# A change to a kernel

A Trainium2 kernel in Tile for eight cores. Each change is traced through the code before it is run; then its result is given, and at the end why.

## The inputs

From the reference program:

~~~python
D_MODEL = 1024
BATCH = 1
SEQ = 256
DEPTH = 2
N_EVEN = (DEPTH + 1) // 2
N_ODD = DEPTH // 2
EPS = 1e-6
ROPE_THETA = 500000.0
Q_BLOCK = 128
MOBA_HEADS = 8
MOBA_HEAD_DIM = 64
MOBA_ROT = MOBA_HEAD_DIM // 4
MOBA_BLOCK = 256
MOBA_TOPK = 3
RET_HEADS = 8
RET_DK = 64
RET_DV = 128
RET_CHUNK = 128
RET_THETA = 10000.0
MOBA_W = MOBA_HEADS * MOBA_HEAD_DIM
RET_QK_W = RET_HEADS * RET_DK
RET_V_W = RET_HEADS * RET_DV
EVEN_IN = 3 * MOBA_W + 2 * RET_QK_W + 2 * RET_V_W
EVEN_OUT = MOBA_W + RET_V_W
MLA_HEADS = 16
MLA_NOPE = 64
MLA_ROPE = 32
MLA_V = 64
MLA_Q_RANK = 512
MLA_KV_RANK = 256
MLA_DOWN = MLA_Q_RANK + MLA_KV_RANK + MLA_ROPE
PEER_HEADS = 8
PEER_NKEYS = 128
PEER_EXPERTS = PEER_NKEYS * PEER_NKEYS
PEER_DKEY = 128
PEER_TOPK = 16
PEER_CHUNK = 128
kernel_name = "hybrid_moba_retnet_mla_peer"
_drawn_inputs = setup_float32
def setup_float32(seed: int = 0) -> dict:
    key = jax.random.key(0)
    ks = jax.random.split(key, 17)
    f32 = jnp.float32
    def nrm(k, shape, scale):
        return jax.random.normal(k, shape, f32) * scale
    def gain(k, shape):
        return 1.0 + 0.02 * jax.random.normal(k, shape, f32)
    return {
        "x": nrm(ks[0], (BATCH, SEQ, D_MODEL), 1.0),
        "attn_norm": gain(ks[1], (DEPTH, D_MODEL)),
        "ffn_norm": gain(ks[2], (DEPTH, D_MODEL)),
        "ev_w_in": nrm(ks[3], (N_EVEN, D_MODEL, EVEN_IN), D_MODEL ** -0.5),
        "ev_ret_gn": gain(ks[4], (N_EVEN, RET_V_W)),
        "ev_w_o": nrm(ks[5], (N_EVEN, EVEN_OUT, D_MODEL), EVEN_OUT ** -0.5),
        "od_w_down": nrm(ks[6], (N_ODD, D_MODEL, MLA_DOWN), D_MODEL ** -0.5),
        "od_q_norm": gain(ks[7], (N_ODD, MLA_Q_RANK)),
        "od_w_uq": nrm(ks[8], (N_ODD, MLA_Q_RANK, MLA_HEADS * (MLA_NOPE + MLA_ROPE)), MLA_Q_RANK ** -0.5),
        "od_kv_norm": gain(ks[9], (N_ODD, MLA_KV_RANK)),
        "od_w_ukv": nrm(ks[10], (N_ODD, MLA_KV_RANK, MLA_HEADS * (MLA_NOPE + MLA_V)), MLA_KV_RANK ** -0.5),
        "od_w_o": nrm(ks[11], (N_ODD, MLA_HEADS * MLA_V, D_MODEL), (MLA_HEADS * MLA_V) ** -0.5),
        "peer_wq": nrm(ks[12], (DEPTH, D_MODEL, PEER_HEADS * PEER_DKEY), D_MODEL ** -0.5),
        "peer_keys": nrm(ks[13], (DEPTH, PEER_HEADS, 2, PEER_NKEYS, PEER_DKEY // 2), (PEER_DKEY // 2) ** -0.5),
        "peer_u": nrm(ks[14], (DEPTH, PEER_EXPERTS, D_MODEL), D_MODEL ** -0.5),
        "peer_v": nrm(ks[15], (DEPTH, PEER_EXPERTS, D_MODEL), PEER_HEADS ** -0.5),
        "final_norm": gain(ks[16], (D_MODEL,)),
    }
def setup_float32(seed=0):
    import zlib
    import numpy as np
    out = dict(_drawn_inputs(seed))
    spreads = {}
    factors = {'od_q_norm': 6.715, 'od_kv_norm': 4.529, 'final_norm': 2.86}
    for name, (base, spread) in spreads.items():
        noise = np.random.default_rng([zlib.crc32(name.encode()), seed]).standard_normal(out[name].shape)
        drawn = base * np.exp(spread * noise) if base else spread * noise
        out[name] = __import__('jax').numpy.asarray(drawn.astype(out[name].dtype))
    for name, factor in factors.items():
        out[name] = (out[name] * factor).astype(out[name].dtype)
    return out
def setup_inputs():
    return {k: jnp.asarray(v).astype(jnp.bfloat16) for k, v in setup_float32(0).items()}
~~~

## The kernel

This version passes the check below. Parts that the changes do not touch are left out, as marked.

~~~python
import numpy as np
import ml_dtypes
import concourse.bass as bass
from concourse import mybir
from concourse.kernels.custom_comms.mesh import tile_mesh_einops_device
BF = mybir.dt.bfloat16
F32 = mybir.dt.float32
F16 = mybir.dt.float16
I32 = mybir.dt.int32
U16 = mybir.dt.uint16
OP = mybir.AluOpType
ACT = mybir.ActivationFunctionType
AX = mybir.AxisListType
G8 = [list(range(8))]
EPS = 1e-6
# ... lines 16 to 24 stand in the diff
        "od_w_uq": (None, None, e),
        "od_w_ukv": (None, None, e),
        "peer_u": (None, e, None),
        "peer_v": (None, e, None),
    }
def _bf(a):
    return np.ascontiguousarray(np.asarray(a, np.float32).astype(ml_dtypes.bfloat16))
def _rope(S, rot, theta):
    inv = 1.0 / (theta ** (np.arange(0, rot, 2, dtype=np.float64) / rot))
    ang = np.arange(S, dtype=np.float64)[None, :] * inv[:, None]
    return np.cos(ang), np.sin(ang)
def _consts():
    ident = np.eye(128)
    tri = np.where(np.arange(128)[None, :] <= np.arange(128)[:, None], 0.0, -1e30)
    iota = np.tile(np.arange(128.0)[None, :], (128, 1))
    r = np.arange(128)
    hm = (r[:, None] // 16 % 2 == np.arange(2)[None, :]) * 1.0
    sel = (r[:, None] % 16 == np.arange(16)[None, :]) * 1.0
# ... lines 43 to 58 left out
    cb = np.concatenate([ident, tri, iota, pm, hm, sel], 1)
    i7 = np.tile(np.arange(128, dtype=np.int32)[None, :], (128, 2)).view(np.float32)
    pos = np.tile(((NC - np.arange(NC)) * PB)[None, :], (128, 1))
    f = lambda a: np.asarray(a, np.float32)
    cf1 = np.concatenate([f(ident), f(pe), f(ce), f(se)], 1)
    cf2 = np.concatenate([i7, f(pos)], 1)
    cf3 = f(cm)
    dec = np.zeros((8, 128, 256))
    for h in range(8):
        lg = np.log(1.0 - 2.0 ** (-5.0 - h))
        d = np.arange(256)[None, :] - np.arange(128)[:, None]
        dec[h] = np.where(d >= 0, np.exp(lg * np.maximum(d, 0)), 0.0) * (64.0 ** -0.5)
    return _bf(cb), cf1, cf2, cf3, f(dec.reshape(1024, 256))
def kernel(tc, ins, outs):
    nc = tc.nc
    V, A, P, T, S = nc.vector, nc.scalar, nc.gpsimd, nc.tensor, nc.sync
    cbn, cf1n, cf2n, cf3n, decn = _consts()
    cbd, cf1d, cf2d, cf3d, decd = [nc.inline_tensor(np.ascontiguousarray(a), nm) for a, nm in
                                   ((cbn, "cb"), (cf1n, "cf1"), (cf2n, "cf2"), (cf3n, "cf3"), (decn, "dec"))]
    pid = S.partition_id()
    with tc.sbuf_pool(name="w", bufs=1) as wp, tc.sbuf_pool(name="act", bufs=1) as ap, \
            tc.sbuf_pool(name="rot", bufs=2) as rot, \
            tc.psum_pool(name="ps", bufs=6) as psp, tc.psum_pool(name="bg", bufs=2) as bgp, \
            tc.manual_schedule(engines={nc.tensor.engine, nc.vector.engine, nc.scalar.engine, nc.sync.engine}):
        def ps(shape, dt=F32, name="ps"):
            return psp.tile(shape, dt, name=name, tag="ps")
# ... lines 85 to 89 left out
        def a2a(dst, src):
            tile_mesh_einops_device(tc, dst, src, rearrange="R p S f -> S p R f", replica_groups=G8)
        x_sb = ap.tile([128, 2, 1024], BF, name="x_sb", tag="gs")
        for a in range(2):
            S.dma_start(out=x_sb[:, a], in_=ins["x"][0][a * 128:(a + 1) * 128, :])
        cb = wp.tile([128, cbn.shape[1]], BF, name="cbt")
        A.dma_start(out=cb[:], in_=cbd[:])
        ident, tri, iota, sumM = cb[:, 0:128], cb[:, 128:256], cb[:, 256:384], cb[:, 384:512]
        hpar, sel = cb[:, 512:514], cb[:, 514:530]
        gra = wp.tile([16, 128], BF, name="gra")
        A.dma_start(out=gra[:], in_=ins["attn_norm"].rearrange("a (b p) -> (a b) p", p=128))
        gr = wp.tile([31, 128], BF, name="gr")
        P.dma_start(out=gr[0:16, :], in_=ins["ffn_norm"].rearrange("a (b p) -> (a b) p", p=128))
        P.dma_start(out=gr[16:20, :], in_=ins["od_q_norm"].rearrange("a (b p) -> (a b) p", p=128))
        P.dma_start(out=gr[20:22, :], in_=ins["od_kv_norm"].rearrange("a (b p) -> (a b) p", p=128))
        P.dma_start(out=gr[22:30, :], in_=ins["final_norm"].rearrange("(b p) -> b p", p=128))
# ... lines 106 to 110 left out
        cf1 = wp.tile([128, cf1n.shape[1]], F32, name="cf1t", tag="cf1")
# ... lines 112 to 124 left out
        cf2 = wp.tile([128, cf2n.shape[1]], F32, name="cf2t")
        S.dma_start(out=cf2[:], in_=cf2d[:])
        wq0 = wp.tile([128, 8, 1024], BF, name="wq0", tag="W2")
# ... lines 128 to 133 left out
        S.dma_start(out=wq0[:, 0:6], in_=wqs[0][:, 0:6])
        i7, posc = cf2[:, 0:256].bitcast(I32), cf2[:, 256:256 + NC]
        wuq = wp.tile([128, 4, 2, 128], BF, name="wuq")
        wukv = wp.tile([128, 2, 256], BF, name="wukv")
        bufA = wp.tile([128, 8, 2048], BF, name="bufA")
        bufB = wp.tile([128, 16, 1024], BF, name="bufB")
        mhalf = wp.tile([128, 2], F32, name="mhalf")
        P.memset(mhalf[:], -0.5)
        epst = wp.tile([128, 1], F32, name="epst")
        P.memset(epst[:], EPS)
        onesD = wp.tile([128, 3, 128], BF, name="onesD")
        P.memset(onesD[:, 0, :], 1.0 / 1024)
        P.memset(onesD[:, 1, :], 1.0 / 512)
        P.memset(onesD[:, 2, :], 1.0 / 256)
        onesF = wp.tile([128, 128], F32, name="onesF")
        P.memset(onesF[:], 1.0)
        identH = wp.tile([128, 128], F16, name="identH")
        P.tensor_copy(identH[:], ident)
        iox = wp.tile([128, 128, 16], BF, name="iox")
        P.tensor_copy(iox[:], iota.unsqueeze(2).to_broadcast((128, 128, 16)))
        qbd = wp.tile([128, 2, 8, 2, 2, 16], BF, name="qbd")
        P.memset(qbd[:], 0.0)
        def warm(n):
            if n == 0:
                return
            t = ps([128, 256])
# ... lines 160 to 169 left out
        def keysT(kn, l):
            pk = ps([128, 8, 128], BF)
            for hh in range(8):
                T.transpose(pk[:, hh, :], kn[:, hh].rearrange("n h d -> n (h d)"), ident)
            kT = wp.tile([128, 8, 128], BF, name=f"kT{l}", tag="kT")
            V.tensor_copy(kT[:], pk[:])
            return kT
        def load_e(l, which, q, dst, dep=None):
            dma_after(dep, out=dst, in_=ins[which][l][q * 512:(q + 1) * 512, :].rearrange("(a p) d -> p a d", p=128))
        bq = lambda q: bufB[:, q * 4:(q + 1) * 4, :]
        def tr_unit(src, a, e, eng):
            tr_split(src, a, e, eng)()
        def tr_split(src, a, e, eng):
            pt = bgp.tile([128, 8, 128], BF, name="bgt", tag="bgt")
            for b in range(8):
                T.transpose(pt[:, b, :], src[:, a, b * 128:(b + 1) * 128], ident)
            dd = bufA[:, :, e * 128:(e + 1) * 128]
            return lambda: (A.copy if eng == "A" else V.tensor_copy)(dd, pt[:])
        ss = ap.tile([128, 2], F32, name="ss")
        junk = ap.tile([128, 2, 1024], BF, name="junk", tag="ag")
        for a in range(2):
            A.activation(junk[:, a], x_sb[:, a, :], ACT.Square, accum_out=ss[:, a:a + 1])
        pts = []
        warm(5)
        for a in range(2):
            pt = ps([128, 8, 128], BF)
# ... lines 196 to 198 left out
            if a == 0:
                pg = ps([128, 64], BF)
# ... lines 201 to 209 left out
        def rstd_x():
            V.tensor_scalar(ms[:], ss[:], 1.0 / 1024, EPS, OP.mult, OP.add)
            P.tensor_tensor(rs[:], ms[:], mhalf[:], OP.pow)
        xh = ap.tile([128, 2, 2, 8, 128], BF, name="xh", tag="ga")
        xf = ap.tile([128, 2, 8, 128], F32, name="xf", tag="gd")
        zsl = [slice(4 * z, 4 * z + 4) for z in range(2)]
        for z in range(2):
            for a in range(2):
                V.tensor_tensor(xf[:, a, zsl[z]], pts[a][:, zsl[z]], gc[:, 4 * z:4 * z + 4].unsqueeze(2).to_broadcast((128, 4, 128)), OP.mult)
                A.copy(xh[:, 0, a, zsl[z]], xf[:, a, zsl[z]])
            for a in range(2):
                (V if z == a else P).tensor_tensor(xh[:, 1, a, zsl[z]], xf[:, a, zsl[z]], xh[:, 0, a, zsl[z]], OP.subtract)
# ... lines 222 to 227 left out
        pqk = [ps([128, 256]) for _ in range(2)]
        qkf = ap.tile([128, 2, 256], F32, name="qkf", tag="qkf")
        def qkproj(j, b0, b1):
# ... lines 231 to 233 left out
            if b1 == 8:
                A.copy(qkf[:, j, :], pqk[j][:])
        qkproj(0, 0, 4)
        qkproj(1, 0, 4)
        prb = ps([128, 256])
# ... lines 239 to 242 left out
        V.tensor_tensor(cer[:], ce, prb[:], OP.mult)
        V.tensor_tensor(ser[:], se, prb[:], OP.mult)
# ... lines 245 to 248 left out
        def vproj(a, b0, b1):
            if b0 == 0:
                pv[a] = ps([128, 320])
# ... lines 252 to 254 left out
        def vev_a(a):
            A.activation(vbt[:, a, :], pv[a][:, 0:192], ACT.Copy, scale=rs[:, a:a + 1])
            A.activation(th[:, a, :], pv[a][:, 192:320], ACT.Tanh, scale=rsh[:, a:a + 1])
        def vev_v(a):
            gx = rot.tile([128, 128], F32, name="gx", tag="gx")
            V.tensor_scalar_mul(gx[:], pv[a][:, 192:320], rs[:, a:a + 1])
            V.scalar_tensor_tensor(sg[:, a, :], th[:, a, :], 1.0, gx[:], OP.add, OP.mult)
        t1 = ap.tile([128, 2, 256], F32, name="t1", tag="rot1")
        t2 = ap.tile([128, 2, 256], F32, name="t2", tag="rot2")
        qk = ap.tile([128, 2, 256], F32, name="qk", tag="ror")
        def rope_j(j):
            pp = ps([128, 256])
            T.matmul(pp[:], peF, qkf[:, j], start=True, stop=True)
            V.tensor_tensor(t1[:, j], qkf[:, j], cer[:], OP.mult)
            V.tensor_tensor(t2[:, j], pp[:], ser[:], OP.mult)
            V.tensor_tensor(qk[:, j], t1[:, j], t2[:, j], OP.add)
# ... lines 271 to 275 left out
        def att_scores(qT, kT):
            sc = ps([128, 384])
            T.matmul(sc[:, 0:128], qT[:, 0:128], kT[:, 0:128], start=True, stop=False)
            T.matmul(sc[:, 0:128], ident, tri, start=False, stop=True)
            T.matmul(sc[:, 128:256], qT[:, 128:256], kT[:, 0:128], start=True, stop=True)
            T.matmul(sc[:, 256:384], qT[:, 128:256], kT[:, 128:256], start=True, stop=False)
            T.matmul(sc[:, 256:384], ident, tri, start=False, stop=True)
            return sc
        ust = {}
        def att_max(sc, scale, nm):
            mx = rot.tile([128, 2], F32, name=nm + "mx", tag="atmx")
            V.reduce_max(mx[:, 0:1], sc[:, 0:128], axis=AX.X)
            V.reduce_max(mx[:, 1:2], sc[:, 128:384], axis=AX.X)
            nm_ = rot.tile([128, 2], F32, name=nm + "nmx", tag="atnmx")
            ust['nms'] = V.tensor_scalar_mul(nm_[:], mx[:], -scale)
            return nm_
        def att_exp(sc, nm_, scale, nm, dt):
            pb = ap.tile([128, 384], dt, name=nm + "pb", tag="atpb" if dt == F32 else "atpb" + nm)
            sm = rot.tile([128, 2], F32, name=nm + "sm", tag="atsm")
            A.activation(pb[:, 0:128], sc[:, 0:128], ACT.Exp, bias=nm_[:, 0:1], scale=scale, accum_out=sm[:, 0:1])
            A.activation(pb[:, 128:384], sc[:, 128:384], ACT.Exp, bias=nm_[:, 1:2], scale=scale, accum_out=sm[:, 1:2])
            return pb, sm
        def att_norm(pb, sm, nm, dt):
            ri = rot.tile([128, 2], F32, name=nm + "ri", tag="atri")
            V.reciprocal(ri[:], sm[:])
            V.tensor_scalar_mul(pb[:, 0:128], pb[:, 0:128], ri[:, 0:1])
            V.tensor_scalar_mul(pb[:, 128:384], pb[:, 128:384], ri[:, 1:2])
        def att_tr(pn, nm, dt, idn, eng):
            pt = ps([128, 384], dt)
            for z in range(3):
                T.transpose(pt[:, z * 128:(z + 1) * 128], pn[:, z * 128:(z + 1) * 128], idn)
            pT = ap.tile([128, 384], dt, name=nm + "pT", tag="atpT" if dt == F32 else "atpT" + nm)
            if eng == "A":
                A.copy(pT[:], pt[:])
# ... lines 310 to 312 left out
        sc = att_scores(qk[0:64, 0, :], qk[0:64, 1, :])
        prs = ps([128, 384])
# ... lines 315 to 317 left out
        nmx = att_max(sc, 0.125, "at")
        pb, sm = att_exp(sc, nmx, 0.125, "at", F32)
        vev_a(0)
        srT = ap.tile([128, 384], F32, name="srT", tag="srT")
        V.tensor_tensor(srT[:, 0:256], prs[:, 0:256], dec[:], OP.mult)
        V.tensor_tensor(srT[:, 256:384], prs[:, 256:384], dec[:, 0:128], OP.mult)
        att_norm(pb, sm, "at", F32)
        vev_v(0)
        vproj(1, 0, 6)
        pT = att_tr(pb, "at", F32, identF, "V")
        vproj(1, 6, 8)
        vev_a(1)
        A.preload_act_table(ACT.Sqrt)
        pr = ps([128, 2, 128])
# ... lines 332 to 342 left out
        A.activation(rr[:], mv[:, :, 1], ACT.Sqrt, bias=epst[:])
        T.transpose(pg[:, 16:47], gr[:], ident[0:31, 0:31])
        pao = ps([64, 256])
# ... lines 346 to 348 left out
        snd0 = ap.tile([128, 8, 128], BF, name="snd0", tag="gs")
        P.memset(snd0[64:128, :, 64:128], 0.0)
        v8 = lambda t: t.rearrange("p (s t) -> p s t", t=32)
        A.copy(snd0[0:64, :, 64:96], v8(pao[:]))
        bo = ap.tile([128, 2, 128], F32, name="bo", tag="hn")
        dr = ap.tile([128, 2, 128], F32, name="dr", tag="dg")
        for a in range(2):
            V.scalar_tensor_tensor(bo[:, a, :], pr[:, a, :], mv[:, a, 0:1], sg[:, a, :], OP.subtract, OP.mult)
        V.reciprocal(rr[:], rr[:])
# ... lines 358 to 362 left out
        V.tensor_tensor(snd0[0:64, :, 96:128], v8(pao[:]), snd0[0:64, :, 64:96], OP.subtract)
        v4_ = lambda t: t.rearrange("p (s t) -> p s t", t=32)
        for a in range(2):
            pbo = ps([128, 128])
            T.matmul(pbo[:], bo[:, a, :], dr[:, a, :], start=True, stop=True)
            sl = slice(4 * a, 4 * a + 4)
            A.activation(snd0[:, sl, 0:32], v4_(pbo[:]), ACT.Copy, scale=hgn[:])
            V.scalar_tensor_tensor(snd0[:, sl, 32:64], v4_(pbo[:]), hgn[:], snd0[:, sl, 0:32], OP.mult, OP.subtract)
        rcv0 = ap.tile([128, 8, 128], BF, name="rcv0", tag="gd")
        a2a(rcv0[:], snd0[:])
        warm(10)
        kT0 = keysT(kn0, 0)
        pxo = ps([128, 8, 32], BF)
# ... lines 376 to 379 left out
        def resid_w0(rcv):
            i_rcv = V.tensor_copy(rcv[64:128, 0:8:2, 64:128], rcv[0:64, 1:8:2, 64:128])
            dma_after(i_rcv, out=wq0[:, 6:8], in_=wqs[0][:, 6:8])
            load_e(0, "peer_u", 0, bq(0), i_rcv)
            pp = ps([128, 8, 64])
# ... lines 385 to 389 left out
            V.tensor_tensor(h[:], h[:], pp[:, :, 0:32], OP.add)
            V.tensor_tensor(h[:], h[:], pp[:, :, 32:64], OP.add)
        def resid_w1(rcv, wo1):
            pp = ps([128, 8, 32])
# ... lines 394 to 396 left out
            return V.tensor_tensor(h[:], h[:], pp[:], OP.add)
        hv = h[:].rearrange("p b (f t) -> p f b t", f=2)
        def resid_half(rcv, hf):
            pp = ps([128, 128])
            for r in range(8):
                T.matmul(pp[:], ident, rcv[:, r, :], start=(r == 0), stop=(r == 7))
            return V.tensor_tensor(hv[:, hf], hv[:, hf], pp[:].rearrange("p (b t) -> p b t", t=16), OP.add)
        def norm_stat(src, nb, gcol, oi, tg, nw=0, fill=None):
            sq = ap.tile([128, nb, 32], BF, name="sq" + tg, tag="sq" + tg)
            A.activation(sq[:], src[:], ACT.Square)
            hg = ap.tile([128, nb, 32], F32, name="hg" + tg, tag="hg" + tg)
            P.tensor_tensor(hg[:], src[:], gc[:, gcol:gcol + nb].unsqueeze(2).to_broadcast((128, nb, 32)), OP.mult)
            pm = ps([128, 32])
            for b in range(nb):
                T.matmul(pm[:], onesD[:, oi, :], sq[:, b, :], start=(b == 0), stop=(b == nb - 1))
            warm(nw)
            r = ap.tile([128, 32], F32, name="rstd" + tg, tag="rstd" + tg)
            A.activation(r[:], pm[:], ACT.Sqrt, bias=epst[:])
            V.reciprocal(r[:], r[:])
            if fill:
                fill()
            return hg, r[:].unsqueeze(1).to_broadcast((128, nb, 32))
        def norm_own(src, nb, gcol, oi, dst, tg="m"):
            hg, r = norm_stat(src, nb, gcol, oi, tg)
            V.tensor_tensor(dst, hg[:], r, OP.mult)
        def allgather(src, nf, nm, dt=BF):
            g = ap.tile([128, 8, nf], dt, name=nm, tag="ag")
            tile_mesh_einops_device(tc, g[:], src, repeat="R p f -> S p R f", replica_groups=G8)
            return g
        def peer(l, gcol, wq, keyT, on_ag, bg, order, on_gd, tail, bgl, vhook, fill=None):
            acts = {}
            def do(n):
                (acts.get(n) or bg[n])() if (n in acts or n in bg) else None
            hg, r = norm_stat(h, 8, gcol, 0, "m", 10, fill)
            hb = ap.tile([128, 8, 32], BF, name="hb", tag="hb")
            V.tensor_tensor(hb[:], hg[:], r, OP.mult)
            g = allgather(hb[:].rearrange("p b t -> p (b t)"), 256, f"pg{l}")
            g4 = g[:].rearrange("p r (b t) -> p r b t", t=32)
            hf = ap.tile([128, 8, 32], F32, name="hf", tag="hn")
            i_hf = V.tensor_tensor(hf[:], hg[:], r, OP.mult)
            hl = ap.tile([128, 8, 2, 32], BF, name="hl", tag="hl")
            A.copy(hl[:, :, 0, :], hb[:])
            V.tensor_tensor(hl[:, :, 1, :], hf[:], hb[:], OP.subtract)
            A.preload_act_table(ACT.Gelu)
            bgl()
            on_ag(i_hf)
            kT = keyT()
            pq = ps([128, 8, 2, 32])
            for hh in range(8):
                for b in range(8):
                    T.matmul(pq[:, hh], wq[:, b, hh * 128:(hh + 1) * 128], hl[:, b].rearrange("p x t -> p (x t)"), start=(b == 0), stop=(b == 7))
            qx = ap.tile([128, 2, 8, 32], BF, name="qx", tag="qh")
            qd = ap.tile([128, 8, 32], F32, name="qd", tag="qd")
# ... lines 450 to 472 stand in the diff
                    for j in range(4):
# ... lines 474 to 621 stand in the diff
                    im = V.tensor_tensor(gav[:, hf_, e:e + 4], gav[:, hf_, e:e + 4], gd[:, hf_].rearrange("p r i t -> p i r t")[:, e:e + 4], OP.mult)
                    if e == 0:
                        on_gd(hf_, im)
            for z in range(4):
# ... lines 626 to 632 stand in the diff
            for hf_ in range(2):
                if hf_ == 1 and l == 1:
                    mul(1)
                for gi, (m0, nm) in enumerate([(0, 4), (4, 4)] if hf_ == 0 else [(0, 4), (4, 2), (6, 1), (7, 1)]):
                    po = ps([128, nm, 128])
                    for e0, e1 in [(0, 16)]:
                        for m in range(m0, m0 + nm):
                            for e in range(e0, e1):
# ... lines 641 to 646 stand in the diff
                        mul(1)
                    dst = snds[hf_][:, :, m0:m0 + nm, :].rearrange("p s b t -> p b s t")
                    src = po[:].rearrange("p b (s t) -> p b s t", t=16)
                    if gi % 2 == 0 or hf_ == 0:
                        i = A.copy(dst, src)
                    else:
                        i = V.tensor_copy(dst, src)
                a2a(rcvt[:, hf_], snds[hf_][:].rearrange("p s b t -> p s (b t)"))
                rcvs.append(rcvt[:, hf_])
            return rcvs
        resid_w0(rcv0)
        ust["t"] = wp.tile([128, 12, 1024], BF, name="ust1", tag="W1")
        us = lambda z: ust["t"][:, z * 4:z * 4 + 4, :]
        usrc = [bq(0), bq(1), us(0), us(1)]
        u1src = [us(2), us(0), us(1), bq(0)]
        def on_ag0(i):
# ... lines 663 to 666 left out
        def trp(k, engs="A"):
            q = k // 2
            for a in range(2):
                aa = (k % 2) * 2 + a
                tr_unit(usrc[q], aa, q * 4 + aa, engs[a % len(engs)])
            if k in (1, 3):
                load_e(0, "peer_v", q, bq(q))
        bg0 = {"pre": lambda: trp(1, "AV"), "post": lambda: None}
        for k in range(2, 8):
            bg0[f"t{k}"] = lambda k=k: trp(k)
        def on_gd0(hf_, i):
            if hf_ == 0:
# ... lines 679 to 681 left out
                for hh in range(2):
                    dma_after(i, out=wuq[:, :, hh, 0:96], in_=ins["od_w_uq"][0].rearrange("(b p) c -> p b c", p=128)[:, :, hh * 96:(hh + 1) * 96])
                dma_after(i, out=wukv[:], in_=ins["od_w_ukv"][0].rearrange("(b p) c -> p b c", p=128))
                dma_after(i, out=tab[:, 0:256], in_=cf3d[:])
                dma_after(i, out=tab[:, 256:288], in_=cf3d[:, bass.ds(pid * 32, 32)])
                ust["kn1"] = load_keys(1, i)
                P.tensor_scalar(wdn[:, :, 800:816], wdn[:, :, 784:800], -1.0, None, OP.mult)
                P.tensor_copy(wdn[:, :, 816:832], wdn[:, :, 768:784])
                P.tensor_scalar(wuq[:, :, :, 96:112], wuq[:, :, :, 80:96], -1.0, None, OP.mult)
                P.tensor_copy(wuq[:, :, :, 112:128], wuq[:, :, :, 64:80])
                ust["wuk"] = wuk = wp.tile([128, 2, 2, 128], BF, name="wuk", tag="dec")
                P.memset(wuk[:], 0.0)
                P.tensor_copy(wuk[:, :, :, 0:64], wukv[:].rearrange("p b (h c) -> p b h c", h=2)[:, :, :, 0:64])
            else:
                for q in range(2):
                    load_e(1, "peer_u", q, u1src[q], i)
        def load_h(q, z, dep):
            dma_after(dep, out=u1src[q][:, 2 * z:2 * z + 2], in_=ins["peer_u"][1][q * 512 + z * 256:q * 512 + z * 256 + 256, :].rearrange("(a p) d -> p a d", p=128))
        def load_late(i):
# ... lines 701 to 707 stand in the diff
        def bgd(n, engs, sep=False):
            fs = []
            for i in range(n):
                q, a = bgs.pop(0)
                fs.append(tr_split(u1src[q], a, q * 4 + a, engs[i]))
            return fs if sep else lambda: [f() for f in fs]
        def bgt(n, engs="A"):
            for i in range(n):
                q, a = bgs.pop(0)
                tr_unit(u1src[q], a, q * 4 + a, engs[i % len(engs)])
        load_late(resid_half(rcvs[0], 0))
        wq1 = ust["wq1"]
        bgt(3, "VA")
        resid_half(rcvs[1], 1)
        wo1 = bufB[:, 8:16, :]
        hn = ap.tile([128, 8, 32], F16, name="hnm", tag="hn")
        hg, r = norm_stat(h, 8, 8, 0, "m", fill=lambda: bgt(2))
        V.tensor_tensor(hn[:], hg[:], r, OP.mult)
        pdc = ps([128, 7, 32])
# ... lines 727 to 734 left out
        P.memset(csn[0:64, 6, :], 0.0)
# ... lines 736 to 738 left out
        P.tensor_tensor(hg2[:], cf[:], gc[:, 32:38].unsqueeze(2).to_broadcast((128, 6, 32)), OP.mult)
        V.tensor_tensor(csn[64:128, 6, :], pdc[64:128, 6, :], tab[64:128, 256:288], OP.mult)
        bgt(1, "V")
        pm2 = ps([128, 2, 32])
# ... lines 743 to 745 left out
        A.activation(r2[:], pm2[:], ACT.Sqrt, bias=epst[:])
        V.reciprocal(r2[:], r2[:])
        bgt(2)
        V.tensor_tensor(csn[:, 0:4, :], hg2[:, 0:4], r2[:, 0].unsqueeze(1).to_broadcast((128, 4, 32)), OP.mult)
        i = V.tensor_tensor(csn[:, 4:6, :], hg2[:, 4:6], r2[:, 1].unsqueeze(1).to_broadcast((128, 2, 32)), OP.mult)
        A.preload_act_table(ACT.Exp)
# ... lines 752 to 754 left out
        bgt(2, "VA")
        bgt(1, "V")
        c4 = cg[:].rearrange("p r (b t) -> p r b t", t=32)
        qm = ap.tile([128, 2, 256], F16, name="qm", tag="ror")
        km = ap.tile([128, 2, 256], F16, name="km", tag="km")
        for hh in range(2):
            pkm = ps([128, 256])
            for b in range(2):
                T.matmul(pkm[:], wuk[:, b, hh], c4[:, :, 4 + b, :], start=(b == 0), stop=False)
            T.matmul(pkm[:], sumM, c4[:, :, 6, :], start=False, stop=True)
            A.copy(km[:, hh], pkm[:])
            pqm = ps([128, 256])
            for b in range(4):
                T.matmul(pqm[:], wuq[:, b, hh, :], c4[:, :, b, :], start=(b == 0), stop=(b == 3))
            V.tensor_tensor(qm[:, hh], pqm[:], tab[:, 0:256], OP.mult)
        ckc = ap.tile([128, 2, 256], F16, name="ckc", tag="sg")
        P.tensor_copy(ckc[:].rearrange("p b (r t) -> p r b t", t=32), c4[:, :, 4:6, :])
# ... lines 772 to 774 left out
        scs = [att_scores(qm[:, hh, :], km[:, hh, :]) for hh in range(2)]
        pvm = ps([128, 2, 2, 64])
# ... lines 777 to 779 left out
        fin = bgd(2, "VA")
        nms = [att_max(scs[hh], sct, f"m{hh}") for hh in range(2)]
        pbs = [att_exp(scs[hh], nms[hh], sct, f"m{hh}", F16) for hh in range(2)]
        A.copy(vm[:], pvm[:])
        load_h(3, 1, ust['nms'])
        for hh in range(2):
            att_norm(pbs[hh][0], pbs[hh][1], f"m{hh}", F16)
        pTs = [att_tr(pbs[hh][0], f"m{hh}", F16, identH[:], "VA"[hh]) for hh in range(2)]
        A.preload_act_table(ACT.Sqrt)
        for hh in range(2):
            pT = pTs[hh]
            po = ps([128, 256])
# ... lines 792 to 795 left out
            i = V.tensor_copy(oT[64 * hh:64 * hh + 64, :], po[64 * hh:64 * hh + 64, :])
        rcvo = ap.tile([128, 8, 32], F16, name="rcvo")
        a2a(rcvo[:], oT[:].rearrange("p (s t) -> p s t", t=32))
        dma_after(i, out=wq1[:, 4:8], in_=wqs[1][:, 4:8])
# ... lines 800 to 802 left out
        fin2 = bgd(2, "AV", True)
        def on_ag1(i):
# ... lines 805 to 807 left out
        def final_a(rcv, hf_):
# ... lines 809 to 812 left out
            V.tensor_tensor(hg[:], hv[:, hf_], gc[:, 38:46].unsqueeze(2).to_broadcast((128, 8, 16)), OP.mult)
            fhb[hf_] = (sq, hg)
        def final_b(hf_):
            sq, hg = fhb[hf_]
            pm = ps([16, 1])
            for b in range(8):
                T.matmul(pm[:], sq[:, b, :], onesD[:, 0, 0:1], start=(b == 0), stop=(b == 7))
            pf = [ps([16, n, 128], BF) for n in (5, 3)]
            for b in range(8):
                T.transpose(pf[b // 5][:, b % 5, :], hg[:, b, :], ident)
            r = ap.tile([16, 1], F32, name=f"rstdf{hf_}", tag="rstdm")
            A.activation(r[:], pm[:], ACT.Sqrt, bias=epst[0:16])
            V.reciprocal(r[:], r[:])
            fo = ap.tile([16, 8, 128], BF, name=f"fo{hf_}", tag="xo")
            V.tensor_scalar_mul(fo[:, 0:5], pf[0][:], r[:])
            A.activation(fo[:, 5:8], pf[1][:], ACT.Copy, scale=r[:])
            fhb[hf_] = fo
        def final_c(hf_):
            fg = wp.tile([16, 8, 1024], BF, name=f"fg{hf_}", tag=("W2", "W1")[hf_])
            tile_mesh_einops_device(tc, fg[:], fhb[hf_][:].rearrange("p b d -> p (b d)"), repeat="R p f -> S p R f", replica_groups=G8)
            S.dma_start(out=outs[0][0].rearrange("(r f p) d -> f p r d", p=16, f=2)[hf_], in_=fg[:])
        def tail1(gi, rcvt):
            if gi == 2:
                final_a(rcvt[:, 0], 0)
# ... lines 837 to 843 stand in the diff
        final_c(1)
~~~

## The check

Each version is built for the chip and then run in the instruction-level simulator with its race detector on. The run must end, and the outputs must be finite and agree with the reference within bounds. A version can fail by a data race, a semaphore race, a deadlock, NaN or inf, wrong values, a read of memory that it has not written, or a refusal by the build. The simulator fills memory that was never written with NaN and refuses most reads of bytes that still belong to an earlier tile. Tile gives a tile its slot at its first write; tiles of one tag take their slots in the order in which the code first writes them, while other ready work may be reordered; a deadlock over slots is found when the kernel is built. The race detector takes semaphore waits and drains, with what follows from them, as order. Queue order serves between TensorE's matmuls and transposes, except in the row-tile case below; on another engine it does not order a compute instruction's write after an earlier compute instruction's read, whatever the distance. It also counts as data races, when nothing orders them, two engines on one PSUM bank and 32-partition quadrant, reads included; two matmuls from different row tiles of one tiling mode into one bank and quadrant; and two Pool instructions in which different Q7 cores both read or both write the same 16 partitions, the cores being counted from each operand's start partition. A wait on an engine's compute instruction covers its earlier compute instructions. Most reads of SBUF or PSUM bytes last written under another tensor's name are refused, padding included.

## Change 1, to the kernel above

~~~diff
--- before.py
+++ after.py
@@ -16,9 +16,8 @@
 SEGS = [(0, 1, 16), (1, 4, 8), (4, 8, 3), (8, 16, 1)]
 NC = 60
 PB = 16384.0
-NA = 6
-ORD0 = "s0 ra0 c0 exp0 q1 t2 c1 t3 s1 rb0 c2 t4 p30 b00 b01 b02 c3 t5 c4 ra1 oh0 exp1 t6 c5 t7 rb1 m0 m1 c6 p31 m2 c7 b10 b11 m3 b12".split()
-ORD1 = "u0 s0 ra0 exp0 q1 v0 rb0 c1 s1 c2 p30 b00 b01 b02 c3 c4 oh0 ra1 exp1 c5 rb1 c6 c7 m0 m1 m2 m3 p31 b10 b11 b12".split()
+ORD0 = "s0 s1 ra0 ra1 c0 t2 c1 rc exp t3 rb c2 t4 c3 p3 b00 b01 b02 t5 c4 o00 o01 b10 b11 b12 t6 c5 o10 o11 t7 c6 m0 m1 m2 c7 m3".split()
+ORD1 = "a0 s0 ra0 u0 s1 ra1 u1 rc exp v0 v1 c2 rb c3 c4 a5 p3 b00 b01 b02 c5 o00 a6 o01 b10 b11 u6 v6 m0 m1 b12 m2 m3 c7".split()
 def input_shard_spec():
     e = ("core_a", "core_b", "hbm")
     return {
@@ -450,23 +449,20 @@
             psc = [None, None]
             def qcopy(f):
                 fs = slice(16 * f, 16 * f + 16)
-                if f == 0:
-                    A.copy(qx[:, 0, :, fs], pq[:, :, 0, fs])
+                A.copy(qx[:, 0, :, fs], pq[:, :, 0, fs])
                 V.tensor_tensor(qd[:, :, fs], pq[:, :, 0, fs], qx[:, 0, :, fs], OP.subtract)
                 V.tensor_tensor(qx[:, 1, :, fs], pq[:, :, 1, fs], qd[:, :, fs], OP.add)
                 for x in range(2):
                     for hh in range(2):
                         for p in range(2):
                             dd = qbd[64 * hh:64 * hh + 64, x, 4 * p:4 * p + 4, f, hh, :]
-                            src = qx[64 * p:64 * p + 64, x, hh::2, 16 * f:16 * f + 16]
-                            if f == 1:
-                                P.tensor_copy(dd, src)
-                            elif x == 0 and hh == 1:
-                                P.tensor_copy(dd, src)
+                            src = qx[64 * p:64 * p + 64, x, hh::2, fs]
+                            if f == 0 and x == 1:
+                                V.tensor_copy(dd, src)
                             elif hh == 0:
                                 A.copy(dd, src)
                             else:
-                                V.tensor_copy(dd, src)
+                                P.tensor_copy(dd, src)
             def scores(f):
                 psc[f] = ps([128, 2, 128])
                 for p in range(2):
@@ -474,148 +470,186 @@
                         for x in range(2):
                             T.matmul(psc[f][32 * j:32 * j + 32, p, :], qbd[:, x, 4 * p + j, f].rearrange("q h t -> q (h t)"), kT[:, 4 * p + j, :], start=(x == 0), stop=(x == 1), tile_position=(0, 32 * j))
             qcopy(0)
-            A.copy(qx[:, 0, :, 16:32], pq[:, :, 0, 16:32])
+            qcopy(1)
             do("pre")
-            acts["q1"] = lambda: qcopy(1)
             ga = ap.tile([128, 16, 256], BF, name="ga", tag="ga")
-            def u_chunk(e2):
-                pu = ps([128, 2, 256])
+            def u_mm(pu, e2, j):
+                e = e2 * 2 + j
+                for b in range(8):
+                    T.matmul(pu[:, j, :], bufA[:, b, e * 128:(e + 1) * 128], g4[:, :, b, :], start=(b == 0), stop=(b == 7))
+            def u_gelu(pu, e2):
+                A.activation(ga[:, e2 * 2:e2 * 2 + 2, :], pu[:], ACT.Gelu)
+            pus = {}
+            def uh(k):
+                pus[k] = ps([128, 2, 256])
+                u_mm(pus[k], k, 0)
+            def um(k):
+                if k not in pus:
+                    uh(k)
+                u_mm(pus[k], k, 1)
+            def uc(k):
+                um(k)
+                u_gelu(pus[k], k)
+            for k in range(8):
+                acts[f"a{k}"] = lambda k=k: uh(k)
+                acts[f"u{k}"] = lambda k=k: um(k)
+                acts[f"v{k}"] = lambda k=k: u_gelu(pus[k], k)
+                acts[f"c{k}"] = lambda k=k: uc(k)
+            def at(shape, dt, nm, tag=None):
+                return ap.tile(shape, dt, name=nm, tag=tag or nm)
+            st = {}
+            v16 = at([128, 2, 2, 16], F32, "v16")
+            top = at([128, 2, 16], F32, "top")
+            cand = at([128, 2, NC], F32, "cand")
+            pos2 = posc.unsqueeze(1).to_broadcast((128, 2, NC))
+            two = lambda t: t.to_broadcast((128, 2, NC))
+            def route_a(f):
+                sc = at([128, 2, 128], F32, f"sc{f}", ("rot1", "rot2")[f])
+                V.scalar_tensor_tensor(sc[:].rearrange("p a n -> p (a n)").bitcast(I32), psc[f][:].rearrange("p b n -> p (b n)").bitcast(I32), -128, i7, OP.bitwise_and, OP.bitwise_or)
                 for j in range(2):
-                    e = e2 * 2 + j
-                    for b in range(8):
-                        T.matmul(pu[:, j, :], bufA[:, b, e * 128:(e + 1) * 128], g4[:, :, b, :], start=(b == 0), stop=(b == 7))
-                return lambda: A.activation(ga[:, e2 * 2:e2 * 2 + 2, :], pu[:], ACT.Gelu)
-            for e2 in range(8):
-                acts[f"c{e2}"] = lambda e2=e2: u_chunk(e2)()
-            acts["u0"] = lambda: acts.update(v0=u_chunk(0))
-            st = [{}, {}]
-            def at(f, shape, dt, nm, tag=None):
-                t = ap.tile(shape, dt, name=f"{nm}{f}", tag=tag or f"{nm}{f}")
-                st[f][nm] = t
-                return t
-            def route_a(f):
-                sc = at(f, [128, 2, 128], F32, "sc", ("rot1", "rot2")[f])
-                V.scalar_tensor_tensor(sc[:].rearrange("p a n -> p (a n)").bitcast(I32), psc[f][:].rearrange("p b n -> p (b n)").bitcast(I32), -128, i7, OP.bitwise_and, OP.bitwise_or)
-                v16 = at(f, [128, 2, 16], F32, "v16")
+                    V.max(v16[:, f, j, 0:8], sc[:, j, :])
                 for j in range(2):
-                    V.max(v16[:, j, 0:8], sc[:, j, :])
+                    V.match_replace(sc[:, j, :], v16[:, f, j, 0:8], sc[:, j, :], -1e30)
                 for j in range(2):
-                    V.match_replace(sc[:, j, :], v16[:, j, 0:8], sc[:, j, :], -1e30)
-                for j in range(2):
-                    V.max(v16[:, j, 8:16], sc[:, j, :])
-                cand = at(f, [128, NC], F32, "cand")
-                code = at(f, [128, NC], F32, "code")
-                i1f = at(f, [128, 16], F32, "i1f")
-                i2f = at(f, [128, 16], F32, "i2f")
-                ix = at(f, [128, 2, 16], I32, "ix")
-                def outer(dst, s1, s2, eng):
-                    o = 0
-                    for a0, a1, nb in SEGS:
-                        na = a1 - a0
-                        n = na * nb
-                        eng.tensor_tensor(dst[:, o:o + n].rearrange("p (x y) -> p x y", y=nb),
-                                          s1[:, a0:a1].unsqueeze(2).to_broadcast((128, na, nb)),
-                                          s2[:, 0:nb].unsqueeze(1).to_broadcast((128, na, nb)), OP.add)
-                        o += n
-                outer(cand, v16[:, 0], v16[:, 1], V)
+                    V.max(v16[:, f, j, 8:16], sc[:, j, :])
+            def outer(dst, s1, s2, eng):
+                o = 0
+                for a0, a1, nb in SEGS:
+                    na = a1 - a0
+                    n = na * nb
+                    sh = (128, 2, na, nb)
+                    eng.tensor_tensor(dst[:, :, o:o + n].rearrange("p f (x y) -> p f x y", y=nb),
+                                      s1[:, :, a0:a1].unsqueeze(3).to_broadcast(sh), s2[:, :, 0:nb].unsqueeze(2).to_broadcast(sh), OP.add)
+                    o += n
+            def route_c():
+                outer(cand, v16[:, :, 0], v16[:, :, 1], V)
+                ix = at([128, 2, 2, 16], I32, "ix")
                 V.tensor_scalar(ix[:], v16[:].bitcast(I32), 127, None, OP.bitwise_and)
-                top = at(f, [128, 16], F32, "top")
-                V.max(top[:, 0:8], cand[:])
-                V.tensor_scalar_mul(i1f[:], ix[:, 0, :], 128.0)
-                V.tensor_copy(i2f[:], ix[:, 1, :])
-                dm = at(f, [128, NC], F32, "dm")
-                V.tensor_scalar(dm[:], cand[:], top[:, 0:1], None, OP.subtract)
+                for f in range(2):
+                    V.max(top[:, f, 0:8], cand[:, f])
+                i1f = at([128, 2, 16], F32, "i1f")
+                i2f = at([128, 2, 16], F32, "i2f")
+                V.tensor_scalar_mul(i1f[:], ix[:, :, 0, :], 128.0)
+                V.tensor_copy(i2f[:], ix[:, :, 1, :])
+                st["dm"] = dm = at([128, 2, NC], F32, "dm")
+                V.tensor_tensor(dm[:], cand[:], two(top[:, :, 0:1]), OP.subtract)
+                st["code"] = code = at([128, 2, NC], F32, "code")
                 outer(code, i1f, i2f, P)
-                P.tensor_tensor(code[:], code[:], posc, OP.add)
-            def do_exp(f):
-                th2 = at(f, [128, NC], F32, "th2")
-                A.activation(th2[:], st[f]["dm"][:], ACT.Tanh, scale=0.5)
-            def route_b(f):
-                cand, code, top, th2 = [st[f][n] for n in ("cand", "code", "top", "th2")]
-                c2_ = at(f, [128, NC], F32, "c2_")
-                V.match_replace(c2_[:], top[:, 0:8], cand[:], -1e30)
-                V.max(top[:, 8:16], c2_[:])
-                ex = at(f, [128, NC], BF, "ex")
+                P.tensor_tensor(code[:], code[:], pos2, OP.add)
+            def do_exp():
+                st["th2"] = th2 = at([128, 2, NC], F32, "th2")
+                A.activation(th2[:], st["dm"][:], ACT.Tanh, scale=0.5)
+            def route_b():
+                code, th2 = st["code"], st["th2"]
+                c2_ = at([128, 2, NC], F32, "c2_")
+                for f in range(2):
+                    V.match_replace(c2_[:, f], top[:, f, 0:8], cand[:, f], -1e30)
+                for f in range(2):
+                    V.max(top[:, f, 8:16], c2_[:, f])
+                ex = at([128, 2, NC], BF, "ex")
                 V.tensor_scalar(ex[:], th2[:], 1.0, None, OP.add)
-                gk = at(f, [128, NC], F32, "gk")
-                kk = at(f, [128, 2, NC], F32, "kk")
-                kt = at(f, [128, 2, 16], F32, "kt")
-                V.scalar_tensor_tensor(kk[:, 0], cand[:], top[:, 15:16], code[:], OP.is_ge, OP.mult)
-                V.tensor_tensor(gk[:], ex[:].bitcast(U16), posc, OP.add)
-                V.max(kt[:, 0, 0:8], kk[:, 0])
-                V.scalar_tensor_tensor(kk[:, 1], cand[:], top[:, 15:16], gk[:], OP.is_ge, OP.mult)
-                V.match_replace(kk[:, 0], kt[:, 0, 0:8], kk[:, 0], -1.0)
-                V.max(kt[:, 1, 0:8], kk[:, 1])
-                V.max(kt[:, 0, 8:16], kk[:, 0])
-                V.match_replace(kk[:, 1], kt[:, 1, 0:8], kk[:, 1], -1.0)
-                V.max(kt[:, 1, 8:16], kk[:, 1])
-                pk3 = at(f, [128, 3, 16], BF, "pk3")
-                ki = at(f, [128, 2, 16], I32, "ki")
-                ij = at(f, [128, 2, 16], I32, "ij")
-                gt = at(f, [128, 16], I32, "gt")
-                gv = at(f, [128, 16], F32, "gv")
-                zs = at(f, [128, 1], F32, "zs")
+                gk = at([128, 2, NC], F32, "gk", "dm")
+                kk = at([128, 2, 2, NC], F32, "kk")
+                kt = at([128, 2, 2, 16], F32, "kt")
+                V.tensor_tensor(c2_[:], cand[:], two(top[:, :, 15:16]), OP.is_ge)
+                V.tensor_tensor(gk[:], ex[:].bitcast(U16), pos2, OP.add)
+                V.tensor_tensor(kk[:, 0], c2_[:], code[:], OP.mult)
+                V.tensor_tensor(kk[:, 1], c2_[:], gk[:], OP.mult)
+                rows = [(c, f) for c in range(2) for f in range(2)]
+                for c, f in rows:
+                    V.max(kt[:, c, f, 0:8], kk[:, c, f])
+                for c, f in rows:
+                    V.match_replace(kk[:, c, f], kt[:, c, f, 0:8], kk[:, c, f], -1.0)
+                for c, f in rows:
+                    V.max(kt[:, c, f, 8:16], kk[:, c, f])
+                pk4 = at([128, 4, 2, 16], BF, "pk4")
+                ki = at([128, 2, 2, 16], I32, "ki")
+                ij = at([128, 3, 2, 16], I32, "ij")
+                gt = at([128, 2, 16], I32, "gt")
+                gv = at([128, 2, 16], F32, "gv")
+                zs = at([128, 2], F32, "zs")
+                vmk = at([128, 8, 2, 16], BF, "vmk")
+                p3 = ps([128, 8, 16])
+                st["r3"] = r3 = at([128, 4, 2, 16], BF, "r3")
+                def spread(c0, c1):
+                    n = 2 * (c1 - c0)
+                    cs = slice(2 * c0, 2 * c1)
+                    V.tensor_tensor(vmk[:, cs], pk4[:, c0:c1].rearrange("p c f k -> p (c f) k").unsqueeze(2).to_broadcast((128, n, 2, 16)),
+                                    hpar.unsqueeze(1).unsqueeze(3).to_broadcast((128, n, 2, 16)), OP.mult)
+                def turn(c0, c1):
+                    for c in range(2 * c0, 2 * c1):
+                        for j in range(4):
+                            sl = slice(32 * j, 32 * j + 32)
+                            T.matmul(p3[sl, c, :], vmk[sl, c].rearrange("p h k -> p (h k)"), sel[sl], start=True, stop=True, tile_position=(32 * j, 32 * j))
+                def back(c0, c1):
+                    V.tensor_copy(r3[:, c0:c1].rearrange("p c f t -> p (c f) t"), p3[:, 2 * c0:2 * c1])
                 V.tensor_copy(ki[:], kt[:])
-                V.tensor_scalar(ki[:], ki[:], 16383, None, OP.bitwise_and)
-                V.tensor_scalar(gt[:], ki[:, 1], 16, None, OP.logical_shift_left)
-                V.tensor_scalar(ij[:, 0], ki[:, 0], 7, None, OP.logical_shift_right)
+                V.tensor_scalar(ij[:, 0], ki[:, 0], 11, 7, OP.logical_shift_right, OP.bitwise_and)
+                V.tensor_scalar(ij[:, 1], ki[:, 0], 7, 15, OP.logical_shift_right, OP.bitwise_and)
+                V.tensor_scalar(ij[:, 2], ki[:, 0], 127, None, OP.bitwise_and)
+                V.tensor_scalar(gt[:], ki[:, 1], 16383, 16, OP.bitwise_and, OP.logical_shift_left)
+                V.tensor_copy(pk4[:, 0:3], ij[:])
                 gu = gt[:].bitcast(F32)
                 V.tensor_scalar(gv[:], gu, -1.0, 2.0, OP.mult, OP.add)
-                V.tensor_scalar(ij[:, 1], ki[:, 0], 127, None, OP.bitwise_and)
+                spread(0, 3)
                 V.reciprocal(gv[:], gv[:])
-                V.tensor_copy(pk3[:, 0:2], ij[:])
-                V.scalar_tensor_tensor(gv[:], gu, 1.0, gv[:], OP.mult, OP.mult, accum_out=zs[:])
-                V.reciprocal(zs[:], zs[:])
-                V.tensor_scalar_mul(pk3[:, 2], gv[:], zs[:])
-                vmk = at(f, [128, 3, 2, 16], BF, "vmk")
-                V.tensor_tensor(vmk[:], pk3[:].unsqueeze(2).to_broadcast((128, 3, 2, 16)),
-                                hpar.unsqueeze(1).unsqueeze(3).to_broadcast((128, 3, 2, 16)), OP.mult)
-            def do_p3(f):
-                p3 = ps([128, 3, 16])
-                vmk = st[f]["vmk"]
-                for c in range(3):
-                    for j in range(4):
-                        sl = slice(32 * j, 32 * j + 32)
-                        T.matmul(p3[sl, c, :], vmk[sl, c].rearrange("p h k -> p (h k)"), sel[sl], start=True, stop=True, tile_position=(32 * j, 32 * j))
-                r3 = at(f, [128, 3, 16], BF, "r3")
-                V.tensor_copy(r3[:], p3[:])
-                g32 = at(f, [128, NA], F32, "g32")
-                A.copy(g32[:], p3[:, 2, 0:NA])
+                V.tensor_tensor(gv[:], gu, gv[:], OP.mult)
+                V.reduce_sum(zs[:], gv[:], axis=AX.X)
+                st["turn"], st["back"] = turn, back
+                def gate_end():
+                    V.reciprocal(zs[:], zs[:])
+                    V.tensor_tensor(pk4[:, 3], gv[:], zs[:].unsqueeze(2).to_broadcast((128, 2, 16)), OP.mult)
+                    spread(3, 4)
+                st["ge"] = gate_end
+            def do_p3():
+                st["turn"](0, 3)
+                st["back"](0, 3)
+                st["ge"]()
             for f in range(2):
                 acts[f"s{f}"] = lambda f=f: scores(f)
                 acts[f"ra{f}"] = lambda f=f: route_a(f)
-                acts[f"exp{f}"] = lambda f=f: do_exp(f)
-                acts[f"rb{f}"] = lambda f=f: route_b(f)
-                acts[f"p3{f}"] = lambda f=f: do_p3(f)
+            acts["rc"] = route_c
+            acts["exp"] = do_exp
+            acts["rb"] = route_b
+            acts["p3"] = do_p3
             oh = wp.tile([128, 2, 2, 128, 16], BF, name=f"oh{l}", tag="W2")
             gs = ap.tile([128, 2, 128, 16], BF, name="gs", tag="gs")
             gd = ap.tile([128, 2, 8, 16, 16], BF, name="gd", tag="gd")
-            def bc(c, hf_):
-                return st[hf_]["r3"][:, c, :].unsqueeze(1).to_broadcast((128, 128, 16))
-            def do_b(hf_, z):
-                if z < 2:
-                    V.tensor_tensor(oh[:, hf_, z], iox[:], bc(z, hf_), OP.is_equal)
-                    for t in range(NA if z == 0 else 0):
-                        o_ = oh[:, hf_, 0, :, t]
-                        A.activation(o_, o_, ACT.Copy, scale=st[hf_]["g32"][:, t:t + 1])
+            def do_b(f, z):
+                r3 = st["r3"]
+                def eq(dst, n, c, t0=0, t1=16):
+                    V.tensor_tensor(dst, iox[:, 0:n, t0:t1], r3[:, c, f, t0:t1].unsqueeze(1).to_broadcast((128, n, t1 - t0)), OP.is_equal)
+                if z == 0:
+                    st[f] = hi, lo = at([128, 8, 16], BF, f"hi{f}", ("kk", "th2")[f]), at([128, 16, 16], BF, f"lo{f}", ("rot1", "rot2")[f])
+                    eq(hi[:], 8, 0)
+                    if f == 0:
+                        eq(lo[:], 16, 1)
+                        st["turn"](3, 4)
+                        st["back"](3, 4)
+                    P.tensor_tensor(hi[:], hi[:], r3[:, 3, f, :].unsqueeze(1).to_broadcast((128, 8, 16)), OP.mult)
+                    if f == 1:
+                        eq(lo[:], 16, 1)
                 else:
-                    o_ = oh[:, hf_, 0, :, NA:16]
-                    V.tensor_tensor(o_, o_, st[hf_]["r3"][:, 2, NA:16].unsqueeze(1).to_broadcast((128, 128, 16 - NA)), OP.mult)
-            def do_oh(hf_):
-                for t4 in range(4):
+                    hi, lo = st[f]
+                    t0, t1 = 8 * z - 8, 8 * z
+                    eq(oh[:, f, 1, :, t0:t1], 128, 2, t0, t1)
+                    V.tensor_tensor(oh[:, f, 0, :, t0:t1].rearrange("p (a b) t -> p a b t", b=16),
+                                    hi[:, :, t0:t1].unsqueeze(2).to_broadcast((128, 8, 16, 8)),
+                                    lo[:, :, t0:t1].unsqueeze(1).to_broadcast((128, 8, 16, 8)), OP.mult)
+            def do_oh(f, z, engs):
+                for t4 in (2 * z, 2 * z + 1):
                     pgt = ps([128, 4, 128])
                     for t in range(4):
-                        T.matmul(pgt[:, t, :], oh[:, hf_, 1, :, t4 * 4 + t], oh[:, hf_, 0, :, t4 * 4 + t], start=True, stop=True)
-                    dst = gs[:, hf_, :, t4 * 4:t4 * 4 + 4].rearrange("p i t -> p t i")
-                    if hf_ == 1 and t4 % 2 == 1:
-                        V.tensor_copy(dst, pgt[:])
-                    else:
-                        A.copy(dst, pgt[:])
-                a2a(gd[:, hf_].rearrange("p r i t -> p r (i t)"), gs[:, hf_].rearrange("p (s i) t -> p s (i t)", s=8))
-            for hf_ in range(2):
+                        T.matmul(pgt[:, t, :], oh[:, f, 1, :, t4 * 4 + t], oh[:, f, 0, :, t4 * 4 + t], start=True, stop=True)
+                    dst = gs[:, f, :, t4 * 4:t4 * 4 + 4].rearrange("p i t -> p t i")
+                    (A.copy if engs[t4 % 2] == "A" else V.tensor_copy)(dst, pgt[:])
+                if z == 1:
+                    a2a(gd[:, f].rearrange("p r i t -> p r (i t)"), gs[:, f].rearrange("p (s i) t -> p s (i t)", s=8))
+            for f in range(2):
                 for z in range(3):
-                    acts[f"b{hf_}{z}"] = lambda hf_=hf_, z=z: do_b(hf_, z)
-                acts[f"oh{hf_}"] = lambda hf_=hf_: do_oh(hf_)
+                    acts[f"b{f}{z}"] = lambda f=f, z=z: do_b(f, z)
+                acts[f"o{f}0"] = lambda f=f: do_oh(f, 0, "AA")
+                acts[f"o{f}1"] = lambda f=f: do_oh(f, 1, "AA" if f else "AV")
             gav = ga[:].rearrange("p e (r f t) -> p f e r t", r=8, f=2)
             def mul(hf_, zs=range(4)):
                 for e in [4 * z for z in zs]:
@@ -626,7 +660,6 @@
                 acts[f"m{z}"] = lambda z=z: mul(0, [z])
             for n in order:
                 do(n)
-            A.preload_act_table(ACT.Sqrt)
             rcvs = []
             snds = [ap.tile([128, 8, 8, 16], BF, name=f"snd{f}", tag=("qkf", "ror")[f]) for f in range(2)]
             rcvt = ap.tile([128, 2, 8, 128], BF, name="rcv", tag="ag")
@@ -641,6 +674,8 @@
                                 T.matmul(po[:, m - m0, :], bufB[:, e, m * 128:(m + 1) * 128], gav[:, hf_, e], start=(e == 0), stop=(e == 15))
                             for n in vhook.get(m + 8 * hf_, ()):
                                 do(n)
+                            if m + hf_ == 1:
+                                A.preload_act_table(ACT.Sqrt)
                             if hf_ == 1:
                                 tail(m, rcvt)
                     if hf_ == 0 and gi == 0 and l == 0:
@@ -701,7 +736,7 @@
             load_e(1, "peer_u", 2, u1src[2], i)
             load_h(3, 0, i)
             ust["wq1"] = load_wq(1, i)
-        rcvs = peer(0, 16, wq0, lambda: kT0, on_ag0, bg0, ORD0, on_gd0, lambda *a: None, bgl=lambda: trp(0, "VA"), vhook={2: ["oh1"]})
+        rcvs = peer(0, 16, wq0, lambda: kT0, on_ag0, bg0, ORD0, on_gd0, lambda *a: None, bgl=lambda: trp(0, "VA"), vhook={})
         wdn, tab, wuk = ust["wdn"], ust["tab"], ust["wuk"]
         kn1 = ust["kn1"]
         bgs = [(q, a) for q in range(4) for a in range(4)]
@@ -837,7 +872,7 @@
             if gi == 4:
                 final_b(0)
                 final_c(0)
-        rcvs = peer(1, 24, wq1, lambda: keysT(kn1, 1), on_ag1, {}, ORD1, lambda *a: None, tail1, fill=fin2[0], bgl=fin2[1], vhook={3: ["oh1"]})
+        rcvs = peer(1, 24, wq1, lambda: keysT(kn1, 1), on_ag1, {}, ORD1, lambda *a: None, tail1, fill=fin2[0], bgl=fin2[1], vhook={0: ["o10"], 1: ["o11"]})
         warm(8)
         final_a(rcvs[1], 1)
         final_b(1)
~~~

### Trace

1. Hunks, in the diff's order.
 - ORD strings: NA removed, both layer orders rewritten; the two routing halves merge into `rc`, `exp`, `rb`, `p3`, and `oh` splits into `o?0`/`o?1`.
 - `qcopy`: both halves run before `pre`; engines for the `qbd` copies reassigned.
 - Expert chunks: split into `a` (first half of the matmuls), `u` (second half), `v` (Gelu) and `c` (all). They touch `ps` tiles and `ga`.
 - Routing: tiles `v16`, `top`, `cand` carry an f axis; `gk` takes tag `dm`; `p3` grows to [128, 8, 16].
 - One-hot: `hi`/`lo` factors on tags `kk`/`th2` and `rot1`/`rot2`; `oh` is built from their product.
 - Sqrt preload moved into the output loop; `vhook` emptied for layer 0 and given `o10`, `o11` for layer 1.

2. `qcopy`. Does `pq` stay live too long, or is `qx` read early? `A.copy(qx[:, 0, :, fs], pq[:, :, 0, fs])` now writes each half before `qd` reads it, and `qx[:, 1]` is written before the copies with x = 1. All readers of `pq` come before `do("pre")`, so its slot is released sooner than before. The Pool copies remain SBUF to SBUF. Nothing is left open here.

3. Index arithmetic of the factored one-hot. The code's low 14 bits are i1*128 + i2. `logical_shift_right` by 11 then `& 7` gives i1 >> 4; shift 7 then `& 15` gives i1 & 15; `& 127` gives i2. For i1 = 127 these are 7 and 15. `oh[:, f, 0]` viewed as "(a b) t" with b = 16 places hi*16 + lo = i1, which is right. Values up to 127 are exact in bf16. `ex` is tanh of a non-positive value plus 1, at most 1.0, whose bits 0x3F80 = 16256 fit under the 16383 mask. The largest sum, 60*16384 + 16383 = 999423, stays under 2^24, where the Trainium skill says the Vector engine's fp32 arithmetic is exact for integers.

4. Shapes of `outer`. The segments give 16 + 3*8 + 4*3 + 8 = 60 = NC. Both sources broadcast to (128, 2, na, nb), the shape of the destination view. `i1f` and `i2f` are written before `outer(code, ...)`, and `v16` for both f is written by `ra0` and `ra1`, which precede `rc` in both orders.

5. `p3`. Could the late gate columns damage columns already there? `turn(0, 3)` writes columns 0 to 5, `back(0, 3)` reads them, `ge` writes `pk4[:, 3]` and `vmk` 6 to 7, and only then does `turn(3, 4)` in `b00` write columns 6 and 7. `start=True` clears bits and not data, as the Trainium skill says of `first_mm` on its PSUM page, and the earlier columns are already evacuated. Row tile j writes partitions 32j to 32j+31 alone, so different row tiles never share a quadrant. `r3[:, 3]` is written before the Pool multiply reads it. This holds.

6. Reused tags. `gk` on `dm`: the last reader of `dm` is the Tanh in `exp`, ahead of `rb` in both orders. `hi0` (256 bytes) on `kk` (960 bytes): the last reader of `kk` is the second `V.max` in `rb`. `hi1` on `th2`: its reader is `ex`. `lo` (512 bytes) on `rot1`/`rot2`: `sc` is finished in `ra`. No first write waits on a release that is later in the order.

7. PSUM slots, six for tag `ps`. The worst stretch of ORD1 is `a5 p3 b00 b01 b02 c5 o00 a6 o01`: `pus[5]` and `p3` are live together, then `pus[6]` with two `pgt` tiles per `o` step. In the early stretch `a0 s0 ra0 u0 s1 ra1 u1`, `pus[0]`, `pus[1]` and one or two `psc` tiles are live. At most four are needed at once, so no slot cycle appears.

8. Does each chunk run exactly once, and does each precede its multiply? ORD0 has c0 to c7, then `c6 m0 m1 m2 c7 m3`. `mul(0, [z])` handles e = 4z to 4z+3; m3 covers e = 12 to 15 and follows c7. That is good. ORD1: chunk 0 is `a0 u0 v0`, chunk 1 `u1 v1`, then c2, c3, c4, `a5 c5`, `a6 u6 v6` and c7. Every chunk occurs once.

9. Now the tail of ORD1: `u6 v6 m0 m1 b12 m2 m3 c7`. Chunk k writes `ga[:, e2 * 2:e2 * 2 + 2, :]`, so c5 writes 10 and 11, v6 writes 12 and 13, and c7 writes 14 and 15. First trip: m0 reads 0 to 3, from chunks 0 and 1, done. Middle: m2 reads 8 to 11, from c4 and c5, done. Last: m3 runs `V.tensor_tensor(gav[:, hf_, e:e + 4], gav[:, hf_, e:e + 4], ...)` with e = 12, reading 12 to 15. Elements 14 and 15 have not been written in this tile, because c7 stands after m3. The old ORD1 ended `c6 c7 m0 m1 m2 m3` and had the writer first.

10. Can scheduling repair this? No. Dependencies follow the order in which instructions are traced. With m3 traced first, the Gelu of c7 becomes a write after m3's read and write, so Tile holds it back until m3 has finished. The `for n in order: do(n)` loop traces exactly in string order, and nothing else writes `ga` entries 14 and 15 before it.

11. What does m3 read? `ga = ap.tile([128, 16, 256], BF, name="ga", tag="ga")` is a fresh tile in layer 1. Its slot was assigned at v0's Gelu, and entries 14 and 15 carry bytes of an earlier occupant of tag `ga`: layer 0's `ga`, or any other tile of that tag in the omitted lines. This is a read of bytes belonging to an earlier tile. If the identical name `ga` were to let it through, c7 would then overwrite half 0 of entries 14 and 15 with ungated Gelu values, since `mul(1)` multiplies only half 1. The matmul over e = 0 to 15 in half 0 would sum those ungated values, giving finite but badly wrong outputs.

12. Remaining places. `vhook={0: ["o10"], 1: ["o11"]}` fires during hf_ = 0, so `gd[:, 1]` is sent before `mul(1)` at hf_ = 1. `b10`, `b11` and `b12` are all traced before that. The Sqrt preload fires at m = 1 of half 0 and m = 0 of half 1, after every Gelu. Layer 0 runs `o10` and `o11` within ORD0. No second fault appears.

13. Weighing. The only fault found is the m3/c7 inversion in ORD1, and it is certain on every schedule. The first thing met should be the refused read of `ga[:, 14:16]` in layer 1's m3. Wrong values are the fallback if the name shared with layer 0's tile hides the stale ownership. The forecast is failure by a read of unwritten or stale tile memory.

Verdict before the run: it reads memory that it has not written, or goes out of bounds (chance of passing: 3 in 100).

### Result

The version read memory that it had not written, or went out of bounds.

~~~text
concourse.bass_interp.WorkerFailure: Worker process crashed during simulation: 1 (exit code 1), 2 (exit code 1), 3 (exit code 1), 4 (exit code 1), 5 (exit code 1), 6 (exit code 1), 7 (exit code 1), 8 (exit code 1)
Worker 1 raised RuntimeError: Attempt to read data for sbuf tensor ga_2157 (id: 154) accessed memory that's potentially conflicting with
- ga_733 (line 475, id: 76)
(The other workers' errors are in this exception's `raised`, and on stderr.)
~~~

## Trying a fix

Step 9 of the trace found this fault. `ga_2157` is layer 1's `ga`; `ga_733` (line 475) is layer 0's, the earlier occupant of tag `ga`, whose bytes `m3` meets before `c7`. A repair has to put `c7` between `m2` and `m3` in `ORD1`, as `ORD0` does.

~~~diff
--- before.py
+++ after.py
@@ -18,5 +18,5 @@
 PB = 16384.0
 ORD0 = "s0 s1 ra0 ra1 c0 t2 c1 rc exp t3 rb c2 t4 c3 p3 b00 b01 b02 t5 c4 o00 o01 b10 b11 b12 t6 c5 o10 o11 t7 c6 m0 m1 m2 c7 m3".split()
-ORD1 = "a0 s0 ra0 u0 s1 ra1 u1 rc exp v0 v1 c2 rb c3 c4 a5 p3 b00 b01 b02 c5 o00 a6 o01 b10 b11 u6 v6 m0 m1 b12 m2 m3 c7".split()
+ORD1 = "a0 s0 ra0 u0 s1 ra1 u1 rc exp v0 v1 c2 rb c3 c4 a5 p3 b00 b01 b02 c5 o00 a6 o01 b10 b11 u6 v6 m0 m1 b12 m2 c7 m3".split()
 def input_shard_spec():
     e = ("core_a", "core_b", "hbm")
~~~

With the Gelu of `c7` traced ahead of `m3`, all of `ga` entries 12 to 15 are written before the multiply reads them. No tile is added, and `pus[7]` needs one `ps` slot when the `o00` and `o01` tiles are already copied out. Layer 0 ran past the same order. What remains is a race or a value fault in layer 1's output loop, with `o10` and `o11` inside it, that the refused read hid. Chance of passing: 90 in 100.

The patched version passed the check.

The pass shows that the patched version clears the refused read and that nothing behind it fails the check, `o10` and `o11` in the output loop included; it was not run on a chip. The patch cures the fault, gives up no part of the change and edits `ORD1` alone. The cause's "has to put `c7` between `m2` and `m3`" is too strict: any place ahead of `m3` at which `c7` can run would supply the missing write.

## Why change 1 failed

The rule that decides is the check's refusal of bytes last written under another tensor's name. `ga` is a new tile in each layer, and `for n in order:` traces the steps as the string lists them, so a Gelu traced after the multiply cannot supply what that multiply reads. Before the change `c6 c7` preceded `m0` in `ORD1`, which protected the same `mul` lines.

A chip would be harmed too (not run). By the code, `m3` would gate stale data and `c7` would then overwrite entries 14 and 15, half 0 included, with ungated Gelu values. `mul(1)` never touches that half, so layer 1's output sum would be wrong.

The trace in hindsight. The forecast was right, by the true cause. Steps 9 to 11 decided it.

Step 9 has one false remark: "The old ORD1 ended `c6 c7 m0 m1 m2 m3`". That sequence stands there, but the string ended `p31 b10 b11 b12`. The finding is unaffected.

The other figures recount correctly: 60 candidates, 999423, 16256, and tiles of 256, 960 and 512 bytes.

The result settles step 11's doubt: the shared name did not hide the stale bytes, since the two layers' tiles count as different tensors. Steps 6 and 7, on tags and PSUM slots, rest partly on omitted lines. A deadlock over slots is found when the kernel is built, and both the failing version and the patched version were built, so their conclusion that no slot cycle exists holds. The count of at most four live tiles is not settled by the runs. Step 12's finding of no second fault agrees with the pass of the patched version.

To carry over. When a change reorders a string of step names that drives tracing, list for each step the index range it reads and confirm that every write whose value it needs comes earlier, separately for each layer's string.
